# A change to a kernel

A Trainium2 kernel in raw Bass. Each change is traced through the code before it is run; then its result is given, and at the end why.

## The inputs

From the reference program:

~~~python
D_MODEL = 2048
BATCH = 1
SEQ = 256
DEPTH = 2
HEAD_DIM = 128
N_MIX_HEADS = D_MODEL // HEAD_DIM
N_ATTN_HEADS = 3 * N_MIX_HEADS // 4
N_SGU_GROUPS = N_MIX_HEADS - N_ATTN_HEADS
SGU_GROUP = HEAD_DIM
ATTN_WIDTH = N_ATTN_HEADS * HEAD_DIM
SGU_WIDTH = N_SGU_GROUPS * SGU_GROUP
MIX_IN = 3 * ATTN_WIDTH + 2 * SGU_WIDTH
CHUNK = 128
DILATED_BRANCHES = ((128, 1), (512, 4), (2048, 16))
BRANCH_BLOCK = 128
ROPE_THETA = 500000.0
ROPE_DIM = HEAD_DIM // 4
CONV_WIDTH = 3
D_FF = -(-8 * D_MODEL // (3 * 256)) * 256
N_EVEN = (DEPTH + 1) // 2
N_ODD = DEPTH // 2
EPS = 1e-6
kernel_name = "hybrid_dilated_attn_sgu_shortconv_adaln"
_drawn_inputs = setup_inputs
def setup_inputs(seed: int = 0) -> dict:
    key = jax.random.key(seed)
    ks = jax.random.split(key, 20)
    nrm = jax.random.normal
    f32 = jnp.float32
    d = D_MODEL
    x = nrm(ks[0], (BATCH, SEQ, d), f32)
    c = nrm(ks[1], (BATCH, d), f32)
    positions = (jnp.arange(SEQ, dtype=jnp.int32)[None, :]
                 + jax.random.randint(ks[2], (BATCH, 1), 0, 4096, dtype=jnp.int32))
    ada_w = nrm(ks[3], (DEPTH, d, 6 * d), f32) * (0.5 * d ** -0.5)
    ada_b = nrm(ks[4], (DEPTH, 6 * d), f32) * 0.02
    norm_mix = 1.0 + 0.02 * nrm(ks[5], (DEPTH, d), f32)
    norm_ffn = 1.0 + 0.02 * nrm(ks[6], (DEPTH, d), f32)
    ab_w_in = nrm(ks[7], (N_EVEN, d, MIX_IN), f32) * d ** -0.5
    sgu_w = nrm(ks[8], (N_EVEN, N_SGU_GROUPS, CHUNK, CHUNK), f32) * CHUNK ** -0.5
    sgu_b = 1.0 + 0.1 * nrm(ks[9], (N_EVEN, N_SGU_GROUPS, CHUNK), f32)
    ab_w_out = nrm(ks[10], (N_EVEN, ATTN_WIDTH + SGU_WIDTH, d), f32) * (ATTN_WIDTH + SGU_WIDTH) ** -0.5
    conv_w_in = nrm(ks[11], (N_ODD, d, 3 * d), f32) * d ** -0.5
    conv_w = nrm(ks[12], (N_ODD, CONV_WIDTH, d), f32) * CONV_WIDTH ** -0.5
    conv_w_out = nrm(ks[13], (N_ODD, d, d), f32) * d ** -0.5
    ffn_w_gate = nrm(ks[14], (DEPTH, d, D_FF), f32) * d ** -0.5
    ffn_w_up = nrm(ks[15], (DEPTH, d, D_FF), f32) * d ** -0.5
    ffn_w_down = nrm(ks[16], (DEPTH, D_FF, d), f32) * D_FF ** -0.5
    final_norm = 1.0 + 0.02 * nrm(ks[17], (d,), f32)
    return {"x": x, "c": c, "positions": positions, "ada_w": ada_w, "ada_b": ada_b,
            "norm_mix": norm_mix, "norm_ffn": norm_ffn, "ab_w_in": ab_w_in,
            "sgu_w": sgu_w, "sgu_b": sgu_b, "ab_w_out": ab_w_out,
            "conv_w_in": conv_w_in, "conv_w": conv_w, "conv_w_out": conv_w_out,
            "ffn_w_gate": ffn_w_gate, "ffn_w_up": ffn_w_up, "ffn_w_down": ffn_w_down,
            "final_norm": final_norm}
def setup_inputs(seed=0):
    import zlib
    import numpy as np
    out = dict(_drawn_inputs(seed))
    spreads = {}
    factors = {'norm_mix': 4.439, 'norm_ffn': 6.395, 'sgu_b': 4.6, 'final_norm': 2.832}
    for name, (base, spread) in spreads.items():
        noise = np.random.default_rng([zlib.crc32(name.encode()), seed]).standard_normal(out[name].shape)
        drawn = base * np.exp(spread * noise) if base else spread * noise
        out[name] = __import__('jax').numpy.asarray(drawn.astype(out[name].dtype))
    for name, factor in factors.items():
        out[name] = (out[name] * factor).astype(out[name].dtype)
    return out
~~~

## The kernel

This version passes the check below. Parts that the changes do not touch are left out, as marked.

~~~python
from contextlib import ExitStack
import numpy as np
import concourse.bass as bass
from concourse import mybir
F32 = mybir.dt.float32
F32R = mybir.dt.float32r
I32 = mybir.dt.int32
ALU = mybir.AluOpType
ACT = mybir.ActivationFunctionType
AX_X = mybir.AxisListType.X
P = 128
D = 2048
S = 256
KT = D // P
HEADS = 12
GROUPS = 4
D_FF = 5632
COLS = 512
SCALE = float(P) ** -0.5
EPS = 1e-6
ROPE_DIM = 32
HALF = ROPE_DIM // 2
ROPE_THETA = 500000.0
MASKED = -1e30
BRANCHES = ((128, 1), (512, 4), (2048, 16))
HALF_PI = float(np.pi / 2)
SIN_MAX = 3.1415925
TWO_PI_A = 6.28125
TWO_PI_B = round((2 * np.pi - TWO_PI_A) * 2**19) / 2**19
TWO_PI_C = 2 * np.pi - TWO_PI_A - TWO_PI_B
ROUND = 12582912.0
RAW = 8
HIGH = 6
ADA_SLOTS = 6
ADA_COLS = 1024
SH_M, SC_M, G_M, SH_F, SC_F, G_F = range(6)
U_IN, U_OUT, U_F0, U_CI, U_CO, U_F1, U_END = 0, 44, 60, 192, 240, 256, 388
PIECES = 2 * U_END
Q, K, V, SG_U, SG_V = (0, 1, 2), (3, 4, 5), (6, 7, 8), 9, 10
IN_ORDER = (0, 3, 6, 1, 4, 7, 2, 5, 8, 10, 9)
EARLY = 6
VISITS = ([(c, (0,)) for c in IN_ORDER]
          + [(c, (k,)) for k in (1, 2, 3) for c in IN_ORDER[:EARLY]]
          + [(c, (1, 2, 3)) for c in IN_ORDER[EARLY:]])
IN_UNITS = [(v, c, k) for v, (c, ks) in enumerate(VISITS) for k in ks]
LAST = {c: v for v, (c, ks) in enumerate(VISITS)}
UNIT_OF = {v: max(u for u, x in enumerate(IN_UNITS) if x[0] == v) for v in range(len(VISITS))}
VISIT_AT = {u: v for v, u in UNIT_OF.items()}
BEFORE = {v: w for v, (c, ks) in enumerate(VISITS) for w in range(v) if VISITS[w][0] == c}
SEEDED = [v for v in BEFORE if len(VISITS[v][1]) == 1]
KEPT = {c: n for n, c in enumerate((0, 3, 1, 4, 2, 5, 9, 10))}
FIRST_OF = {k: min(u for u, x in enumerate(IN_UNITS) if x[2] == k) for k in range(4)}
G_OUT = len(VISITS)
CHUNKS = 11
HALVES = (range(0, 6), range(6, 11))
FEED_UNITS = 12 * CHUNKS
F_VISITED = 4
F_UNITS = [(k, c, w) for k in range(4) for c in range(F_VISITED) for w in range(2)]
GROUP_UNITS = ([len(ks) for c, ks in VISITS] + 4 * [4] + len(F_UNITS) * [1] + (12 - 2 * F_VISITED) * [4] + 4 * [6]
# ... lines 60 to 62 left out
G_CI = G_F0 + 30 + 6 * F_VISITED
G_CO, G_F1 = G_CI + 12, G_CI + 16
GROUP_END = [sum(GROUP_UNITS[:g + 1]) - 1 for g in range(len(GROUP_UNITS))]
OUT_UNITS = ([(n, k) for ks in ((0, 1), (3, 2)) for n in range(2) for k in ks]
             + [(n, k) for n in range(2, 4) for k in range(4)])
OUT_LAST = {n: u for u, (n, k) in enumerate(OUT_UNITS)}
GROUP_END[G_OUT:G_OUT + 4] = [U_OUT + OUT_LAST[n] for n in range(4)]
CLOSING = {2 * u + 1: g for g, u in enumerate(GROUP_END)}
USED_TO = [0]
for _v in range(PIECES):
    USED_TO.append(USED_TO[-1] + (_v not in CLOSING))
def visited(f, c):
    return f == 0 and c < F_VISITED
def gate_group(f, c):
    if f:
        return G_F1 + 2 * c + (4 if c >= 6 else 0)
    if c < F_VISITED:
        return G_F0 + 6 * F_VISITED + 2 * c
    return G_F0 + 6 * F_VISITED + 2 * c + (4 if c >= 6 else 0)
def chunk_frames(f, half):
    at = [{}, {}, {}]
    for i, c in enumerate(half):
        first = 6 * F_VISITED + 2 * c
        for d, n in zip(at, (first, first + 1, first + 3) if visited(f, c) else (8 * i + 3, 8 * i + 7, 8 * i + 9)):
            d[n] = c
    return at
ADA = ([(0, SH_M, q) for q in range(4)] + [(0, G_M, n) for n in range(2)]
       + [(0, SH_F, q) for q in range(4)] + [(0, G_F, n) for n in range(2)]
       + [(1, w, n) for w in (SC_M, SH_M, SC_F, G_M, SH_F, G_F) for n in range(2)])
QUARTERS = 4
QUARTER_OF = {j: (k, q) for k, w in ((0, SH_M), (1, SH_F)) for q in range(4) for j in (ADA.index((0, w, q)),)}
GATES = ((0, G_M), (0, G_F), (1, G_M), (1, G_F))
OPS = [(j, k) for j in range(len(ADA)) for k in range(KT)]
ANGLES_AT, TRIG_AT = 3, 5
REDUCE_AT = {9: 1, 15: 2, 21: 3}
def is_row(j):
    return ADA[j][1] in (G_M, G_F)
def cols_done(layer, which, n):
    return COLS_BEFORE[ADA.index((layer, which, n)), 0] + 1
def rows_done(layer, which, n):
    return ROWS_BEFORE[ADA.index((layer, which, n)), 1] + 1
def norm_mod(k, layer, which, q):
    return cols_done(layer, which, q // 2 if k > 1 else q)
def norm_gain(k, q):
    return 8 + 2 * (k - 2) + q // 2 + 1 if k > 1 else 4 * k + q + 1
ADA_PACE = ((-1, KT), (8, 32), (20, 64), (U_F0 - 1, 130), (U_F0 + 17, 160), (U_F0 + 42, 192), (U_F1 + 14, 384), (U_END, 384))
def ada_to(u):
    for (u0, a0), (u1, a1) in zip(ADA_PACE, ADA_PACE[1:]):
        if u <= u1:
            return a0 + (a1 - a0) * (max(u, u0) - u0) // (u1 - u0)
SCORE_UNIT = (28, 29, 30, 33, 34, 35, 36, 37, 38, 39, 41, 42)
SCORE_AT = {u: n for n, u in enumerate(SCORE_UNIT)}
QK_TURNS = ((26, 0, 0, 0), (28, 0, 1, 0), (27, 0, 0, 1), (29, 0, 1, 1), (30, 1, 0, 0), (32, 1, 1, 0),
            (34, 1, 0, 1), (35, 1, 1, 1), (36, 2, 0, 0), (37, 2, 1, 0), (38, 2, 0, 1), (40, 2, 1, 1))
QK_TURNS = tuple(sorted(QK_TURNS))
QK_AT = {u: [b for b, q in enumerate(QK_TURNS) if q[0] == u] for u in range(46)}
QK_INDEX = {q[1:]: b for b, q in enumerate(QK_TURNS)}
BOUNDARY = [u + d for u in (U_F0, U_CI, U_F1) for d in (-2, -1, 0, 1)]
ADA_REDUCE = {}
for j in range(QUARTERS, len(ADA)):
    u = next(u for u in range(U_END) if ada_to(u) > OPS.index((j, KT - 1))) + 2
    free = [v for v in range(u, U_END) if v - 4 not in SCORE_UNIT and v not in BOUNDARY]
    ADA_REDUCE[j] = tuple(free[:2]) if is_row(j) else tuple(free[:1])
F_TURNS = {max(ADA_REDUCE[j][0], U_F0 + q + 1): q for j, (k, q) in QUARTER_OF.items() if k and q}
ADA_AT = {u: [(j, n) for j, at in ADA_REDUCE.items() for n, v in enumerate(at) if v == u] for u in range(U_END)}
REDUCED = [(q, 0) for q in range(QUARTERS)] + [r for u in range(U_END) for r in ADA_AT[u]]
RED_INDEX = {r: n for n, r in enumerate(REDUCED)}
ROWS_BEFORE = {r: sum(is_row(j) for j, n in REDUCED[:i]) for i, r in enumerate(REDUCED)}
COLS_BEFORE = {r: i - ROWS_BEFORE[r] for i, r in enumerate(REDUCED)}
RES = ([(G_OUT + n, n, t, n == 3) for n in range(4) for t in range(2)]
# ... lines 133 to 137 left out
RES_GATE = ((0, G_M), (0, G_F), (0, G_F), (1, G_M), (1, G_F), (1, G_F))
R_OUT, R_F0, R_CO, R_F1 = 0, 8, 24, 32
BY_VE = [sum(r[3] for r in RES[:i]) for i in range(len(RES) + 1)]
BY_POOL = [i - BY_VE[i] for i in range(len(RES) + 1)]
NORM_RES = (None, R_OUT, R_F0 + 8, R_CO, R_F1 + 8)
NORM_OF = {r: k for k in range(1, 5) for r in range(NORM_RES[k], NORM_RES[k] + 8)}
SCALED_VE = [(1, 0), (1, 1)] + [(k, i) for k in (2, 3) for i in (0, 2)]
SCALED_SA = [(k, i) for k in range(4) for i in range(8) if (k, i) not in SCALED_VE]
TURN_BANKS = ((4, 5, 6), (4, 5, 6), (4, 5, 6), (4, 5, 6))
TURNS = 2 * [[(t, q) for q in range(4) for t in range(2)]] + 3 * [((0, 0), (0, 1), (1, 0), (1, 1), (0, 2), (1, 2), (0, 3), (1, 3))]
def reduced_by(u):
    done = [is_row(j) for v in range(u + 1) for j, n in ADA_AT[v]]
    return sum(done), len(done) - sum(done)
def heads_by(u):
    return sum(v + 4 <= u for v in SCORE_UNIT)
def acc_bank(g, t):
    return 2 * (g % 2) + t
def mod_column(layer, which, n):
    return 6 * KT * layer + KT * which + n
def decoder_kernel(nc, x_in, c_col, pos, ada_w, ada_b, g_mix, g_ffn, w_in, sgu_w, sgu_b, w_out,
                   conv_in, conv_w, conv_out, ff_gate, ff_up, ff_down, g_fin, freq_in, ident_in,
                   mask_in, out):
    with ExitStack() as ctx:
        def sb(name, shape, dt=F32):
            return ctx.enter_context(nc.sbuf_tensor(name, shape, dt))
        def sems(names):
            return [ctx.enter_context(nc.semaphore(n)) for n in names.split()]
        ARENA = 68
        sb("arena", [P, ARENA * 256])
        base = nc.sbuf_base - ARENA * 1024
        def at(name, kb, shape, dt=F32):
            return nc.alloc_sbuf_tensor_at(name, [P, *shape], dt, offset=base + kb * 1024)
# ... lines 170 to 195 left out
        final = nc.alloc_sbuf_tensor_at("final", [P, 8, COLS], F32, offset=nc.sbuf_base - KT * 2 * S * 4)
        raw = sb("raw", [P, RAW, 2, COLS])
        wlo = nc.alloc_sbuf_tensor_at("wlo", [P, RAW, 2, COLS], F32R, offset=nc.sbuf_base - RAW * 2 * COLS * 4)
        whi = [sb(f"whi{s}", [P, 2, COLS], F32R) for s in range(HIGH)]
        ada = sb("ada", [P, ADA_SLOTS, ADA_COLS])
        acc = sb("acc", [P, 2, ADA_COLS])
        grow = sb("grow", [P, D])
        tmp = sb("tmp", [P, 2, COLS])
        junk = sb("junk", [P, COLS], mybir.dt.bfloat16)
        warm = sb("warm", [P, 4])
        mod = sb("mod", [P, 12 * KT])
        adab = sb("adab", [P, 12 * KT])
        gain = sb("gain", [P, 4, KT])
        gsc = sb("gsc", [P, KT])
        cact = sb("cact", [P, KT])
        cwt = sb("cwt", [P, 3, KT])
        eps = sb("eps", [P, 2])
        ones = sb("ones", [P, P])
        ident = sb("ident", [P, P])
        sgub = sb("sgub", [P, GROUPS])
        freq = sb("freq", [P, HALF])
        posi = sb("posi", [P, 2], I32)
        posf = sb("posf", [P, 2])
        ang, turns, angc = (sb(n, [P, 2, HALF]) for n in ("ang", "turns", "angc"))
        cosf = sb("cosf", [P, 2, ROPE_DIM])
        sinf = sb("sinf", [P, 2, ROPE_DIM])
        ss = sb("ss", [P, 2, 4])
        ms, std, rstd = (sb(n, [P, 2]) for n in ("ms", "std", "rstd"))
        mx, nmx, den, rden = (sb(n, [P, HEADS, 2]) for n in ("mx", "nmx", "den", "rden"))
        ps = ctx.enter_context(nc.psum_tensor("ps", [P, 8, COLS], F32))
        Q_BANK, S_BANK, P_BANK, O_BANK, ADA_BANK = 4, 5, 6, 7, 7
# ... lines 227 to 230 left out
        hi_ready, lo_ready, piece_used = sems("hi_ready lo_ready piece_used")
        acc_done = sems("acc_done0 acc_done1")
        acc_free = sems("acc_free0 acc_free1 acc_free2 acc_free3")
        ada_step, ada_init, red_done, mod_done, row_done = sems("ada_step ada_init red_done mod_done row_done")
        pool_const, tril_ready, cact_ready, ang_step, trig_ready = sems(
            "pool_const tril_ready cact_ready ang_step trig_ready")
        x_pool, x_ve, sq_done, ms_ready, std_ready, rstd_ready, gsc_ready = sems(
            "x_pool x_ve sq_done ms_ready std_ready rstd_ready gsc_ready")
        xn_ready, turned, hf_ready, hf_ve, h_hi, h_ready = sems("xn_ready turned hf_ready hf_ve h_hi h_ready")
        rope_step, rope_ready, qk_turned, qk_copied = sems("rope_step rope_ready qk_turned qk_copied")
        sc_done, sc_used, mx_done, nmx_ready, e_done, rden_done, p_ready = sems(
            "sc_done sc_used mx_done nmx_ready e_done rden_done p_ready")
        pt_done, pt_copied, o_done, o_hi, o_ready = sems("pt_done pt_copied o_done o_hi o_ready")
        seeded, = sems("seeded")
        gelu_ready, mix_done, gated_ready, sg_turned, sg_hi, sg_ready = sems(
            "gelu_ready mix_done gated_ready sg_turned sg_hi sg_ready")
        y_turned, tap0, tap1, conv_ready = sems("y_turned tap0 tap1 conv_ready")
        gb_turned, cv_ready, cv_hi, cv_done = sems("gb_turned cv_ready cv_hi cv_done")
        act_turned, act_hi, act_ready = sems("act_turned act_hi act_ready")
        gained, out_ready, out_act = sems("gained out_ready out_act")
        N_CONST = 10
        def consumed(engine, v):
            if v in CLOSING:
                engine.wait_ge(acc_done[1], CLOSING[v] + 1)
            else:
                engine.wait_ge(piece_used, USED_TO[v + 1])
        def summed(engine, a):
            j, k = OPS[a]
            engine.wait_ge(ada_step, KT * j + k + 1)
        def scaled(engine, k, i):
            if (k, i) in SCALED_VE:
                engine.wait_ge(hf_ve, 4 * SCALED_VE.index((k, i)) + 4)
            else:
                engine.wait_ge(hf_ready, 4 * SCALED_SA.index((k, i)) + 4)
        def columns_of(v, j):
            layer, which, n = ADA[j]
            if j in QUARTER_OF:
                return v[:, :].rearrange("p (w f) -> p w f", f=KT)[:, which:which + 2, 4 * n:4 * n + 4]
            col = mod_column(layer, which, 8 * n)
            return v[:, col:col + 8]
        def kept_of(c, t):
            return kept[:, KEPT[c], t, :] if c in KEPT else vtok[:, t, COLS * (c - 6):COLS * (c - 5)]
        def fkept_of(c, w):
            return fkept[:, 2 * (2 - c) + w] if c < 3 else fkept3[:, w]
        def whole(engine, c):
            for t in range(2):
                freed(engine, LAST[c], t)
        def freed(engine, g, t):
            engine.wait_ge(acc_free[acc_bank(g, t)], g // 2 + 1)
        def rows(w):
            return w.rearrange("(t p) n -> p t n", p=P)
        def layer_rows(w):
            return w.rearrange("l (t p) n -> l p t n", p=P)
        ada_v, gate_v, up_v, down_v = (layer_rows(w) for w in (ada_w, ff_gate, ff_up, ff_down))
        w_in_v, w_out_v, conv_in_v, conv_out_v = (rows(w) for w in (w_in, w_out, conv_in, conv_out))
        def piece_of(v, k, n):
            return v[:, 2 * k:2 * k + 2, COLS * n:COLS * n + COLS]
# ... lines 288 to 322 left out
            def load_piece(v):
                if v >= RAW:
                    consumed(sp, v - RAW)
                sp.dma_start(raw[:, v % RAW], next(where)).then_inc(raw_loaded[v % RAW], 16)
# ... lines 327 to 364 left out
        def _(pool):
            def rope(i, kind):
# ... lines 367 to 377 left out
                pool.wait_ge(rope_step, 3 * n + 3)
                nc.gpsimd.tensor_tensor(zz, ra[:, :, :, :], rb[:, :, :, :], ALU.add).then_inc(rope_ready, 1)
                pool.wait_ge(rope_ready, n + 1)
            def residual(r):
                g, n, t, on_ve = RES[r]
                freed(pool, g, t)
                xs = x[:, t, COLS * n:COLS * n + COLS]
                nc.gpsimd.tensor_tensor(xs, xs, tmp[:, r % 2, :], ALU.add).then_inc(x_pool, 1)
            nc.gpsimd.memset(ones[:, :], 1.0).then_inc(pool_const, 1)
            nc.gpsimd.memset(eps[:, :], EPS).then_inc(pool_const, 1)
            pool.wait_ge(const_loaded, 16 * N_CONST)
            nc.gpsimd.affine_select(out=wst[:, :, :], in_=wst[:, :, :], compare_op=ALU.is_ge, fill=0.0, base=0,
# ... lines 390 to 403 left out
        def _(sa):
            def hi_piece(v):
                if v >= HIGH:
                    consumed(sa, v - HIGH)
                sa.wait_ge(raw_loaded[v % RAW], 16 * (v // RAW + 1))
                nc.scalar.activation(whi[v % HIGH][:, :, :], raw[:, v % RAW], ACT.Copy).then_inc(hi_ready, 1)
            def hi_next(u, half):
                if 2 * (u + 2) + half < PIECES:
                    hi_piece(2 * (u + 2) + half)
            def keep_row(u):
                for j, n in ADA_AT[u]:
                    if is_row(j):
                        half = ADA[j][2]
                        gate = GATES.index(ADA[j][:2])
                        if gate:
                            g = RES[(R_OUT, R_F0 + 8, R_CO)[gate - 1] + 7][0]
                            freed(sa, g, 1)
                        sa.wait_ge(red_done, RED_INDEX[j, n] + 1)
                        col = ADA_COLS * half + COLS * n
                        nc.scalar.activation(grow[:, col:col + COLS], ps[:, ADA_BANK, :], ACT.Copy).then_inc(row_done, 1)
            def evict(dst, g, t, func=ACT.Copy):
                sa.wait_ge(acc_done[t], g + 1)
                nc.scalar.activation(dst, ps[:, acc_bank(g, t), :], func).then_inc(acc_free[acc_bank(g, t)], 1)
            def seed(src, g, t, before):
                freed(sa, before, t)
                freed(sa, g - 2, t)
                nc.scalar.activation(ps[:, acc_bank(g, t), :], src, ACT.Copy).then_inc(seeded, 1)
            def square_of(s, n, t):
                if s:
                    sa.wait_ge(sq_done, s)
                nc.scalar.activation(junk[:, :], x[:, t, COLS * n:COLS * n + COLS], ACT.Square,
                                     accum_out=ss[:, t, n:n + 1]).then_inc(sq_done, 1)
            def square(r):
                g, n, t, on_ve = RES[r]
                if on_ve:
                    sa.wait_ge(x_ve, BY_VE[r + 1])
                else:
                    sa.wait_ge(x_pool, BY_POOL[r + 1])
                square_of(8 * NORM_OF[r] + r % 8, n, t)
            def norm_std(k, t):
                sa.wait_ge(ms_ready, 2 * k + t + 1)
                nc.scalar.activation(std[:, t:t + 1], ms[:, t:t + 1], ACT.Sqrt, bias=eps[:, 0:1], scale=1.0 / D)\
                    .then_inc(std_ready, 1)
            def norm_xn(k, i):
                t, q = TURNS[k][i]
                sa.wait_ge(rstd_ready, 2 * k + t + 1)
                if i >= 3:
                    sa.wait_ge(turned, 8 * k + i - 2)
                nc.scalar.activation(xns[k][:, i % 3, :], x[:, t, COLS * q:COLS * q + COLS], ACT.Identity,
                                     scale=rstd[:, t:t + 1]).then_inc(xn_ready, 1)
            def norm_scaled(k, i, layer, sh):
                t, q = TURNS[k][i]
                sa.wait_ge(turned, 8 * k + i + 1)
                sa.wait_ge(gsc_ready, norm_gain(k, q))
                sa.wait_ge(mod_done, norm_mod(k, layer, sh, q))
                if 8 * k + i >= 3:
                    sa.wait_ge(h_ready, 8 * k + i - 2)
                for m in range(4):
                    f = 4 * q + m
                    col = mod_column(layer, sh, f)
                    nc.scalar.activation(hfs[k][:, i % 3, P * m:P * m + P], ps[:, TURN_BANKS[k][i % len(TURN_BANKS[k])], P * m:P * m + P], ACT.Identity,
                                         bias=mod[:, col:col + 1], scale=gsc[:, f:f + 1]).then_inc(hf_ready, 1)
            def norm_hi(k, i):
                t, q = TURNS[k][i]
                scaled(sa, k, i)
                nc.scalar.activation(h[:, 4 * q:4 * q + 4, P * t:P * t + P],
                                     hfs[k][:, i % 3, :].rearrange("p (m t) -> p m t", m=4), ACT.Copy).then_inc(h_hi, 1)
            def head_hi(n):
                m = SCORE_AT.get(n - 4)
                if m is not None:
                    sa.wait_ge(o_done, m + 1)
                    nc.scalar.activation(mixed[:, m, 0:S], ps[:, O_BANK, 0:S], ACT.Copy).then_inc(o_hi, 1)
            def norm_quarter(q):
                for i in (2 * q, 2 * q + 1):
                    norm_scaled(0, i, 0, SH_M)
                    norm_hi(0, i)
                for i in (2 * q + 3, 2 * q + 4):
                    if i < 8:
                        norm_xn(0, i)
            def keep_visit(v, t):
                if v not in BEFORE or v in SEEDED:
                    evict(kept_of(VISITS[v][0], t), v, t)
                if v + 2 < G_OUT and v + 2 in SEEDED:
                    seed(kept_of(VISITS[v + 2][0], t), v + 2, t, BEFORE[v + 2])
# ... lines 488 to 569 left out
                                r = (R_F0, R_F1)[f] + 8 + 2 * ((n - nu) // nd - 1)
                                square(r)
                                square(r + 1)
                    u += nu + 4 * nd
            sa.wait_ge(c_loaded, 16)
            nc.scalar.activation(cact[:, :], cact[:, :], ACT.Silu).then_inc(cact_ready, 1)
            for dst, src in ((freq[:, :], freq_in), (posi[:, :], pos), (adab[:, :], ada_b), (gain[:, 0:2, :], g_mix),
                             (gain[:, 2:4, :], g_ffn), (cwt[:, :, :], conv_w), (ident[:, :], ident_in),
                             (mask[:, :], mask_in), (wst[:, :, :], sgu_w), (sgub[:, :], sgu_b)):
                sa.dma_start(dst, src).then_inc(const_loaded, 16)
            sa.wait_ge(pool_const, 2)
            sa.wait_ge(x_loaded, 16)
            for n in range(4):
# ... lines 583 to 593 left out
            for n in range(46):
# ... lines 595 to 617 left out
                for b in QK_AT[n]:
# ... lines 619 to 622 left out
                    nc.scalar.activation(qkT[:, kind, 2 * p:2 * p + 2, :],
                                         ps[:, Q_BANK, :].rearrange("p (h t) -> p h t", h=2), ACT.Copy).then_inc(qk_copied, 1)
                m = SCORE_AT.get(n - 2)
                if m is not None:
                    sa.wait_ge(pt_done, m + 1)
                    if m >= 2:
                        sa.wait_ge(o_done, m - 1)
                    nc.scalar.activation(probT[:, m % 2, :], ps[:, P_BANK, 0:3 * P], ACT.Copy).then_inc(pt_copied, 1)
                head_hi(n)
                m = SCORE_AT.get(n)
# ... lines 633 to 637 left out
                if n == 45:
                    for p in range(2):
                        sa.wait_ge(sg_turned, p + 1)
                        nc.scalar.activation(mixed[:, HEADS + 2 * p:HEADS + 2 * p + 2, 0:S],
                                             ps[:, 6 - p, :].rearrange("p (g t) -> p g t", g=2), ACT.Copy).then_inc(sg_hi, 1)
                if n in REDUCE_AT:
                    norm_quarter(REDUCE_AT[n])
# ... lines 645 to 706 left out
        def _(ve):
            def lo_piece(v):
                ve.wait_ge(hi_ready, v + 1)
                nc.vector.tensor_tensor(wlo[:, v % RAW], raw[:, v % RAW], whi[v % HIGH][:, :, :].bitcast(F32),
                                        ALU.subtract).then_inc(lo_ready, 1)
            def lo_next(u, half):
                if 2 * (u + 2) + half < PIECES:
                    lo_piece(2 * (u + 2) + half)
            def ada_op(a):
                j, k = OPS[a]
                layer, which, n = ADA[j]
                to, src, c = acc[:, j % 2, :], ada[:, a % ADA_SLOTS, :], cact[:, k:k + 1]
                if k == 0 and j >= 2:
                    ve.wait_ge(red_done, RED_INDEX[j - 2, int(is_row(j - 2))] + 1)
                if k == 0 and is_row(j):
                    col = mod_column(layer, which, 8 * n)
                    nc.vector.tensor_tensor(to.rearrange("p (m q) -> p m q", m=8),
                                            ident[:, :].unsqueeze(1).to_broadcast([P, 8, P]),
                                            adab[:, col:col + 8].unsqueeze(2).to_broadcast([P, 8, P]), ALU.mult)\
                        .then_inc(ada_init, 1)
                    ve.wait_ge(ada_init, sum(is_row(i) for i in range(j)) + 1)
                ve.wait_ge(ada_loaded[a % ADA_SLOTS], 16 * (a // ADA_SLOTS + 1))
                if k == 0 and not is_row(j):
                    nc.vector.tensor_scalar(to, src, c, None, ALU.mult).then_inc(ada_step, 1)
                else:
                    if k:
                        ve.wait_ge(ada_step, KT * j + k)
                    nc.vector.scalar_tensor_tensor(out=to, in0=src, scalar=c, in1=to, op0=ALU.mult, op1=ALU.add)\
                        .then_inc(ada_step, 1)
            def ada_ops(u):
                for a in range(ada_to(u - 1), ada_to(u)):
                    ada_op(a)
            def keep_cols(j):
                ve.wait_ge(red_done, RED_INDEX[j, 0] + 1)
                of = ps[:, ADA_BANK, COLS - 8:COLS]
                if j in QUARTER_OF:
                    of = of.rearrange("p (w f) -> p w f", w=2)
                nc.vector.tensor_tensor(columns_of(mod, j), of, columns_of(adab, j), ALU.add).then_inc(mod_done, 1)
            def keep_mod(u):
                for j, n in ADA_AT[u]:
                    if not is_row(j):
                        keep_cols(j)
                        if j in QUARTER_OF:
                            quarter_gain(j)
            def quarter_gain(j):
                k, q = QUARTER_OF[j]
                col = mod_column(0, ADA[j][1] + 1, 4 * q)
                ve.wait_ge(mod_done, cols_done(*ADA[j]))
                nc.vector.scalar_tensor_tensor(out=gsc[:, 4 * q:4 * q + 4], in0=mod[:, col:col + 4], scalar=1.0,
                                               in1=gain[:, 2 * k, 4 * q:4 * q + 4], op0=ALU.add, op1=ALU.mult)\
                    .then_inc(gsc_ready, 1)
            def scale_gain(layer, sc, n, of):
                ve.wait_ge(mod_done, cols_done(layer, sc, n))
                col = mod_column(layer, sc, 8 * n)
                nc.vector.scalar_tensor_tensor(out=gsc[:, 8 * n:8 * n + 8], in0=mod[:, col:col + 8], scalar=1.0,
                                               in1=gain[:, of, 8 * n:8 * n + 8], op0=ALU.add, op1=ALU.mult)\
                    .then_inc(gsc_ready, 1)
            def mean(k, t):
                ve.wait_ge(sq_done, 8 * k + 6 + t + 1)
                nc.vector.tensor_reduce(ms[:, t:t + 1], ss[:, t, :], AX_X, ALU.add).then_inc(ms_ready, 1)
            def inverse(k, t):
                ve.wait_ge(std_ready, 2 * k + t + 1)
                nc.vector.reciprocal(rstd[:, t:t + 1], std[:, t:t + 1]).then_inc(rstd_ready, 1)
            def norm_lo(k, i):
                t, q = TURNS[k][i]
                hi = h[:, 4 * q:4 * q + 4, P * t:P * t + P]
                src = hfs[k][:, i % 3, :].rearrange("p (m t) -> p m t", m=4)
                if k:
                    scaled(ve, k, i)
                    nc.vector.tensor_copy(hi, src).then_inc(h_hi, 1)
                ve.wait_ge(h_hi, 8 * k + i + 1)
                nc.vector.tensor_tensor(h[:, 4 * q:4 * q + 4, S + P * t:S + P * t + P], src, hi.bitcast(F32),
                                        ALU.subtract).then_inc(h_ready, 1)
            def norm_scaled(k, i, layer, sh):
                t, q = TURNS[k][i]
                ve.wait_ge(turned, 8 * k + i + 1)
                ve.wait_ge(gsc_ready, norm_gain(k, q))
                ve.wait_ge(mod_done, norm_mod(k, layer, sh, q))
                for m in range(4):
                    f = 4 * q + m
                    col = mod_column(layer, sh, f)
                    nc.vector.tensor_scalar(hfs[k][:, i % 3, P * m:P * m + P],
                                            ps[:, TURN_BANKS[k][i % len(TURN_BANKS[k])], P * m:P * m + P],
                                            gsc[:, f:f + 1], mod[:, col:col + 1], ALU.mult, ALU.add).then_inc(hf_ve, 1)
            def norm(k, layer, sh, of, u):
                scale_gain(layer, sh + 1, 0, of)
                scale_gain(layer, sh + 1, 1, of)
# ... lines 794 to 821 left out
            def residual(r):
                g, n, t, on_ve = RES[r]
                layer, which = RES_GATE[r // 8]
                ve.wait_ge(acc_done[t], g + 1)
                ve.wait_ge(row_done, rows_done(layer, which, n // 2))
                if r >= 2 and RES[r - 2][3]:
                    ve.wait_ge(x_ve, BY_VE[r - 1])
# ... lines 829 to 832 left out
                if on_ve:
                    freed(ve, g, t)
                    ve.wait_ge(x_pool, BY_POOL[r])
                    xs = x[:, t, COLS * n:COLS * n + COLS]
                    nc.vector.tensor_tensor(xs, xs, tmp[:, r % 2, :], ALU.add).then_inc(x_ve, 1)
            def norm_first(u):
                lo_next(u - 2, 0)
# ... lines 840 to 893 left out
            def head_lo(n):
                m = SCORE_AT.get(n - 4)
                if m is not None:
                    ve.wait_ge(o_hi, m + 1)
                    nc.vector.tensor_tensor(mixed[:, m, S:2 * S], ps[:, O_BANK, 0:S], mixed[:, m, 0:S].bitcast(F32),
                                            ALU.subtract).then_inc(o_ready, 1)
            def add_visit(v):
                for t in range(2):
                    of = kept_of(VISITS[v][0], t)
                    ve.wait_ge(acc_done[t], v + 1)
                    freed(ve, BEFORE[v], t)
                    nc.vector.tensor_tensor(of, ps[:, acc_bank(v, t), :], of, ALU.add).then_inc(acc_free[acc_bank(v, t)], 1)
            def angle(n, ins):
                ins.then_inc(ang_step, 1)
                ve.wait_ge(ang_step, n)
# ... lines 909 to 939 left out
            for n in range(46):
# ... lines 941 to 975 left out
                if n == 45:
                    for p in range(2):
                        k = HEADS + 2 * p
                        ve.wait_ge(sg_hi, p + 1)
                        nc.vector.tensor_tensor(mixed[:, k:k + 2, S:2 * S],
                                                ps[:, 6 - p, :].rearrange("p (g t) -> p g t", g=2),
                                                mixed[:, k:k + 2, 0:S].bitcast(F32), ALU.subtract).then_inc(sg_ready, 1)
                keep_mod(n)
                ada_ops(n)
# ... lines 985 to 1059 left out
            def store(t, n):
                to, r = final[:, 4 * t + n, :], rstd[:, t:t + 1]
                if n < 3:
                    ve.wait_ge(gained, 3 * t + n + 1)
                    nc.vector.tensor_scalar(to, to, r, None, ALU.mult).then_inc(out_ready, 1)
                else:
                    nc.vector.scalar_tensor_tensor(out=to, in0=x[:, t, COLS * n:COLS * n + COLS], scalar=r,
                                                   in1=gfin[:, COLS * n:COLS * n + COLS], op0=ALU.mult, op1=ALU.mult)\
                        .then_inc(out_ready, 1)
# ... lines 1069 to 1081 left out
        def _(pe):
            def half_unit(u, g, t, first, last, of, k0, half):
                v = 2 * u + half
                on = g in SEEDED
# ... lines 1086 to 1096 left out
                if last and half == 1:
                    ins.then_inc(acc_done[t], 1)
                elif t == 1:
                    ins.then_inc(piece_used, 1)
            def begin(g, t):
                if g in SEEDED:
                    pe.wait_ge(seeded, 2 * SEEDED.index(g) + t + 1)
                elif g >= 2:
                    freed(pe, g - 2, t)
            def unit(u, g, n, nu, of, ready=None, value=None, k0=None):
                for half in range(2):
                    for t in range(2):
                        if n == 0 and half == 0:
                            begin(g, t)
                        if ready is not None and half == 0:
                            pe.wait_ge(ready, value(t))
                        half_unit(u, g, t, n == 0 and g not in SEEDED, n == nu - 1, of, 4 * n if k0 is None else k0, half)
            def tokens_unit(u, g, t, n, nu, of, k0=None, between=None):
                if n == 0:
                    begin(g, t)
                for half in range(2):
                    half_unit(u, g, t, n == 0, n == nu - 1, of, 4 * n if k0 is None else k0, half)
                    if half == 0 and between is not None:
                        norm_turn(*between)
            def last_units(u, g, nu, of, k=None):
                for t in range(2):
                    for d in range(2):
                        tokens_unit(u + d, g, t, nu - 2 + d, nu, of, None, (k, 0) if k and t and d else None)
            def ready_sums(j, n):
                summed(pe, OPS.index((j, KT - 1)))
                if COLS_BEFORE[j, n]:
                    pe.wait_ge(mod_done, COLS_BEFORE[j, n])
                if ROWS_BEFORE[j, n]:
                    pe.wait_ge(row_done, ROWS_BEFORE[j, n])
                return acc[:, j % 2, :]
            def reduce_cols(j):
                sums = ready_sums(j, 0)
                for n in range(8):
                    ins = nc.tensor.matmul(ps[:, ADA_BANK, COLS - 8 + n:COLS - 7 + n], sums[:, P * n:P * n + P],
                                           ones[:, 0:1], start=True, stop=True)
                ins.then_inc(red_done, 1)
            def reduce_row(j, n):
                sums = ready_sums(j, n)
                nc.tensor.matmul(ps[:, ADA_BANK, :], ones[:, :], sums[:, COLS * n:COLS * n + COLS],
                                 start=True, stop=True).then_inc(red_done, 1)
            def reduce_ada(u):
                for j, n in ADA_AT[u]:
                    if heads_by(u):
                        pe.wait_ge(o_ready, min(HEADS, heads_by(u)))
                    if is_row(j):
                        reduce_row(j, n)
                    else:
                        reduce_cols(j)
            def turn(to, src):
                return nc.tensor.transpose(to, src, ident[:, :])
            def norm_turn(k, i):
                pe.wait_ge(xn_ready, 8 * k + i + 1)
                banks = TURN_BANKS[k]
                if i >= len(banks):
                    scaled(pe, k, i - len(banks))
                for m in range(4):
                    ins = turn(ps[:, banks[i % len(banks)], P * m:P * m + P], xns[k][:, i % 3, P * m:P * m + P])
                ins.then_inc(turned, 1)
            def norm_units(k, u, g):
                norm_turn(k, 1)
# ... lines 1162 to 1176 left out
            def feed(f, u0):
                u = u0
                for half in HALVES:
                    nd, nu = len(half), 8 * len(half)
                    silu_at, prod_at, turn_at = chunk_frames(f, half)
                    for n in range(nu + 4 * nd):
# ... lines 1183 to 1207 left out
                        if f == 0 or u + n >= u0 + 4:
# ... lines 1209 to 1211 left out
                            if n in turn_at:
                                c = turn_at[n]
                                for t in range(2):
# ... lines 1215 to 1218 left out
                                    for m in range(4):
                                        ins = turn(ps[:, 4 + t, P * m:P * m + P], prod[:, t, P * m:P * m + P])
                                    ins.then_inc(act_turned, 1)
                            reduce_ada(u + n)
                    u += nu + 4 * nd
            def out_unit(n):
                m, k = OUT_UNITS[n]
                ks = [q for i, q in OUT_UNITS if i == m]
                ready, value = None, HEADS
                if m == 0:
                    ready = sg_ready if k == 3 else o_ready
                    value = 2 if k == 3 else 4 * k + 4
                unit(U_OUT + n, G_OUT + m, ks.index(k), 4, mixed, ready, lambda t: value, 4 * k)
            def heads_out(n):
                m = SCORE_AT.get(n - 4)
                if m is not None:
# ... lines 1235 to 1238 left out
                    if rows:
                        pe.wait_ge(row_done, rows)
                    pe.wait_ge(mod_done, QUARTERS + cols)
                    whole(pe, V[m // 4])
                    nc.tensor.matmul(ps[:, O_BANK, 0:S], vtok[:, 0, P * m:P * m + P], probT[:, m % 2, 0:S],
                                     start=True, stop=False)
                    nc.tensor.matmul(ps[:, O_BANK, P:S], vtok[:, 1, P * m:P * m + P], probT[:, m % 2, S:3 * P],
                                     start=False, stop=True).then_inc(o_done, 1)
            pe.wait_ge(pool_const, 2)
            pe.wait_ge(const_loaded, 16 * N_CONST)
            norm_turn(0, 0)
            reduce_cols(0)
            norm_turn(0, 1)
            for n in range(46):
# ... lines 1253 to 1263 left out
                for b in QK_AT[n]:
# ... lines 1265 to 1270 left out
                    for m in range(2):
                        for t in range(2):
                            col = P * (2 * p + m)
                            ins = turn(ps[:, Q_BANK, S * m + P * t:S * m + P * t + P], kept[:, KEPT[(Q, K)[kind][i]], t, col:col + P])
                    ins.then_inc(qk_turned, 1)
                m = SCORE_AT.get(n)
                if m is not None:
# ... lines 1278 to 1285 left out
                if m is not None:
# ... lines 1287 to 1289 left out
                    for q in range(3):
                        ins = turn(ps[:, P_BANK, P * q:P * q + P], prob[:, m % 2, P * q:P * q + P])
                    ins.then_inc(pt_done, 1)
                heads_out(n)
                if n == 44:
                    pe.wait_ge(tril_ready, 1)
                    pe.wait_ge(sc_used, HEADS)
                    pe.wait_ge(qk_copied, len(QK_TURNS))
                    pe.wait_ge(gelu_ready, 1)
                    for t in range(2):
# ... lines 1300 to 1365 left out
def mask_constant():
    dist = np.arange(S)[:, None] - np.arange(S)[None, :]
    count = sum((dist >= 0) & (dist % d == 0) & (dist // d <= w // d) for w, d in BRANCHES)
    m = np.where(count > 0, np.log(np.maximum(count, 1)), MASKED).astype(np.float32)
    return np.concatenate([m[:P, :P], m[P:]], axis=1)
def rope_constant():
    freq = (np.float32(ROPE_THETA) ** (-np.arange(0, ROPE_DIM, 2, dtype=np.float32) / np.float32(ROPE_DIM)))
    return np.broadcast_to(freq.astype(np.float32), (P, HALF))
def kernel(**inputs):
# ... lines 1375 to 1377 left out
    def columns(v):
        return np.moveaxis(v.reshape(*v.shape[:-1], -1, P), -1, 0)
# ... lines 1380 to 1404 left out
    aps = {k: nc.dram_tensor(k, v.shape, mybir.dt.from_np(v.dtype), kind="ExternalInput").ap()
           for k, v in arrays.items()}
    out = nc.dram_tensor("out", (S, D), F32, kind="ExternalOutput").ap()
# ... lines 1408 to 1411 left out
~~~

## The check

Each version is built for the chip and then run in the instruction-level simulator with its race detector on. The run must end, and the outputs must be finite and agree with the reference within bounds. A version can fail by a data race, a semaphore race, a deadlock, NaN or inf, wrong values, a read of memory that it has not written, or a refusal by the build. The simulator fills memory that was never written with NaN and refuses most reads of bytes that still belong to an earlier tile. The race detector takes semaphore waits and drains, with what follows from them, as order. Queue order serves between TensorE's matmuls and transposes, except in the row-tile case below; on another engine it does not order a compute instruction's write after an earlier compute instruction's read, whatever the distance. It also counts as data races, when nothing orders them, two engines on one PSUM bank and 32-partition quadrant, reads included; two matmuls from different row tiles of one tiling mode into one bank and quadrant; and two Pool instructions in which different Q7 cores both read or both write the same 16 partitions, the cores being counted from each operand's start partition. A wait on an engine's compute instruction covers its earlier compute instructions. Most reads of SBUF or PSUM bytes last written under another tensor's name are refused, padding included.

## Change 1, to the kernel above

~~~diff
--- before.py
+++ after.py
@@ -97,8 +97,11 @@
 REDUCE_AT = {9: 1, 15: 2, 21: 3}
 def is_row(j):
     return ADA[j][1] in (G_M, G_F)
+def halves(j):
+    return 1 if j in QUARTER_OF else 2
 def cols_done(layer, which, n):
-    return COLS_BEFORE[ADA.index((layer, which, n)), 0] + 1
+    j = ADA.index((layer, which, n))
+    return COLS_BEFORE[j, halves(j) - 1] + 1
 def rows_done(layer, which, n):
     return ROWS_BEFORE[ADA.index((layer, which, n)), 1] + 1
 def norm_mod(k, layer, which, q):
@@ -121,8 +124,8 @@
 ADA_REDUCE = {}
 for j in range(QUARTERS, len(ADA)):
     u = next(u for u in range(U_END) if ada_to(u) > OPS.index((j, KT - 1))) + 2
-    free = [v for v in range(u, U_END) if v - 4 not in SCORE_UNIT and v not in BOUNDARY]
-    ADA_REDUCE[j] = tuple(free[:2]) if is_row(j) else tuple(free[:1])
+    free = [v for v in range(u, U_END) if v - 4 not in SCORE_UNIT and v not in BOUNDARY and not (is_row(j) and v - 4 in BOUNDARY)]
+    ADA_REDUCE[j] = tuple(free[:halves(j)])
 F_TURNS = {max(ADA_REDUCE[j][0], U_F0 + q + 1): q for j, (k, q) in QUARTER_OF.items() if k and q}
 ADA_AT = {u: [(j, n) for j, at in ADA_REDUCE.items() for n, v in enumerate(at) if v == u] for u in range(U_END)}
 REDUCED = [(q, 0) for q in range(QUARTERS)] + [r for u in range(U_END) for r in ADA_AT[u]]
@@ -199,7 +202,9 @@
         whi = [sb(f"whi{s}", [P, 2, COLS], F32R) for s in range(HIGH)]
         ada = sb("ada", [P, ADA_SLOTS, ADA_COLS])
         acc = sb("acc", [P, 2, ADA_COLS])
+        acc_low = nc.alloc_sbuf_tensor_at("acc_low", [P, 2, ADA_COLS], F32R, offset=nc.sbuf_base - 2 * ADA_COLS * 4)
         grow = sb("grow", [P, D])
+        grow_high = nc.alloc_sbuf_tensor_at("grow_high", [P, D], F32R, offset=nc.sbuf_base - D * 4)
         tmp = sb("tmp", [P, 2, COLS])
         junk = sb("junk", [P, COLS], mybir.dt.bfloat16)
         warm = sb("warm", [P, 4])
@@ -210,13 +215,15 @@
         cact = sb("cact", [P, KT])
         cwt = sb("cwt", [P, 3, KT])
         eps = sb("eps", [P, 2])
-        ones = sb("ones", [P, P])
+        ones_r = sb("ones_r", [P, P], F32R)
+        ones = nc.alloc_sbuf_tensor_at("ones", [P, P], F32, offset=nc.sbuf_base - P * 4)
         ident = sb("ident", [P, P])
         sgub = sb("sgub", [P, GROUPS])
         freq = sb("freq", [P, HALF])
         posi = sb("posi", [P, 2], I32)
         posf = sb("posf", [P, 2])
         ang, turns, angc = (sb(n, [P, 2, HALF]) for n in ("ang", "turns", "angc"))
+        csum = nc.alloc_sbuf_tensor_at("csum", [P, 4], F32, offset=nc.sbuf_base - 2 * HALF * 4)
         cosf = sb("cosf", [P, 2, ROPE_DIM])
         sinf = sb("sinf", [P, 2, ROPE_DIM])
         ss = sb("ss", [P, 2, 4])
@@ -234,6 +241,7 @@
         ada_step, ada_init, red_done, mod_done, row_done = sems("ada_step ada_init red_done mod_done row_done")
         pool_const, tril_ready, cact_ready, ang_step, trig_ready = sems(
             "pool_const tril_ready cact_ready ang_step trig_ready")
+        ones_ready, row_hi, row_lo = sems("ones_ready row_hi row_lo")
         x_pool, x_ve, sq_done, ms_ready, std_ready, rstd_ready, gsc_ready = sems(
             "x_pool x_ve sq_done ms_ready std_ready rstd_ready gsc_ready")
         xn_ready, turned, hf_ready, hf_ve, h_hi, h_ready = sems("xn_ready turned hf_ready hf_ve h_hi h_ready")
@@ -241,7 +249,7 @@
         sc_done, sc_used, mx_done, nmx_ready, e_done, rden_done, p_ready = sems(
             "sc_done sc_used mx_done nmx_ready e_done rden_done p_ready")
         pt_done, pt_copied, o_done, o_hi, o_ready = sems("pt_done pt_copied o_done o_hi o_ready")
-        seeded, = sems("seeded")
+        seeded, cols_summed = sems("seeded cols_summed")
         gelu_ready, mix_done, gated_ready, sg_turned, sg_hi, sg_ready = sems(
             "gelu_ready mix_done gated_ready sg_turned sg_hi sg_ready")
         y_turned, tap0, tap1, conv_ready = sems("y_turned tap0 tap1 conv_ready")
@@ -264,10 +272,14 @@
                 engine.wait_ge(hf_ready, 4 * SCALED_SA.index((k, i)) + 4)
         def columns_of(v, j):
             layer, which, n = ADA[j]
-            if j in QUARTER_OF:
-                return v[:, :].rearrange("p (w f) -> p w f", f=KT)[:, which:which + 2, 4 * n:4 * n + 4]
-            col = mod_column(layer, which, 8 * n)
-            return v[:, col:col + 8]
+            return v[:, :].rearrange("p (w f) -> p w f", f=KT)[:, which:which + 2, 4 * n:4 * n + 4]
+        def half_columns(v, j, n):
+            layer, which, q = ADA[j]
+            col = mod_column(layer, which, 8 * q + 4 * n)
+            return v[:, col:col + 4]
+        def row_columns(j, n):
+            first = ADA_COLS * ADA[j][2] + COLS * n
+            return slice(first, first + COLS)
         def kept_of(c, t):
             return kept[:, KEPT[c], t, :] if c in KEPT else vtok[:, t, COLS * (c - 6):COLS * (c - 5)]
         def fkept_of(c, w):
@@ -408,19 +420,25 @@
                 sa.wait_ge(raw_loaded[v % RAW], 16 * (v // RAW + 1))
                 nc.scalar.activation(whi[v % HIGH][:, :, :], raw[:, v % RAW], ACT.Copy).then_inc(hi_ready, 1)
             def hi_next(u, half):
+                if half:
+                    row_high_part(u)
                 if 2 * (u + 2) + half < PIECES:
                     hi_piece(2 * (u + 2) + half)
-            def keep_row(u):
-                for j, n in ADA_AT[u]:
+            def row_high_part(u):
+                for j, n in ADA_AT.get(u + 1, ()):
                     if is_row(j):
-                        half = ADA[j][2]
                         gate = GATES.index(ADA[j][:2])
                         if gate:
                             g = RES[(R_OUT, R_F0 + 8, R_CO)[gate - 1] + 7][0]
                             freed(sa, g, 1)
+                        summed(sa, OPS.index((j, KT - 1)))
+                        nc.scalar.activation(grow_high[:, row_columns(j, n)], acc[:, j % 2, COLS * n:COLS * n + COLS],
+                                             ACT.Copy).then_inc(row_hi, 1)
+            def keep_row(u):
+                for j, n in ADA_AT[u]:
+                    if is_row(j):
                         sa.wait_ge(red_done, RED_INDEX[j, n] + 1)
-                        col = ADA_COLS * half + COLS * n
-                        nc.scalar.activation(grow[:, col:col + COLS], ps[:, ADA_BANK, :], ACT.Copy).then_inc(row_done, 1)
+                        nc.scalar.activation(grow[:, row_columns(j, n)], ps[:, ADA_BANK, :], ACT.Copy).then_inc(row_done, 1)
             def evict(dst, g, t, func=ACT.Copy):
                 sa.wait_ge(acc_done[t], g + 1)
                 nc.scalar.activation(dst, ps[:, acc_bank(g, t), :], func).then_inc(acc_free[acc_bank(g, t)], 1)
@@ -573,6 +591,8 @@
                     u += nu + 4 * nd
             sa.wait_ge(c_loaded, 16)
             nc.scalar.activation(cact[:, :], cact[:, :], ACT.Silu).then_inc(cact_ready, 1)
+            sa.wait_ge(pool_const, 1)
+            nc.scalar.activation(ones_r[:, :], ones[:, :], ACT.Copy).then_inc(ones_ready, 1)
             for dst, src in ((freq[:, :], freq_in), (posi[:, :], pos), (adab[:, :], ada_b), (gain[:, 0:2, :], g_mix),
                              (gain[:, 2:4, :], g_ffn), (cwt[:, :, :], conv_w), (ident[:, :], ident_in),
                              (mask[:, :], mask_in), (wst[:, :, :], sgu_w), (sgub[:, :], sgu_b)):
@@ -710,6 +730,8 @@
                 nc.vector.tensor_tensor(wlo[:, v % RAW], raw[:, v % RAW], whi[v % HIGH][:, :, :].bitcast(F32),
                                         ALU.subtract).then_inc(lo_ready, 1)
             def lo_next(u, half):
+                if half:
+                    row_low_part(u)
                 if 2 * (u + 2) + half < PIECES:
                     lo_piece(2 * (u + 2) + half)
             def ada_op(a):
@@ -717,7 +739,7 @@
                 layer, which, n = ADA[j]
                 to, src, c = acc[:, j % 2, :], ada[:, a % ADA_SLOTS, :], cact[:, k:k + 1]
                 if k == 0 and j >= 2:
-                    ve.wait_ge(red_done, RED_INDEX[j - 2, int(is_row(j - 2))] + 1)
+                    ve.wait_ge(red_done, RED_INDEX[j - 2, halves(j - 2) - 1] + 1)
                 if k == 0 and is_row(j):
                     col = mod_column(layer, which, 8 * n)
                     nc.vector.tensor_tensor(to.rearrange("p (m q) -> p m q", m=8),
@@ -736,18 +758,32 @@
             def ada_ops(u):
                 for a in range(ada_to(u - 1), ada_to(u)):
                     ada_op(a)
+            def row_low_part(u):
+                for j, n in ADA_AT.get(u + 1, ()):
+                    if is_row(j):
+                        ve.wait_ge(row_hi, ROWS_BEFORE[j, n] + 1)
+                        nc.vector.tensor_tensor(acc_low[:, j % 2, COLS * n:COLS * n + COLS],
+                                                acc[:, j % 2, COLS * n:COLS * n + COLS], grow_high[:, row_columns(j, n)].bitcast(F32),
+                                                ALU.subtract).then_inc(row_lo, 1)
             def keep_cols(j):
                 ve.wait_ge(red_done, RED_INDEX[j, 0] + 1)
-                of = ps[:, ADA_BANK, COLS - 8:COLS]
-                if j in QUARTER_OF:
-                    of = of.rearrange("p (w f) -> p w f", w=2)
+                of = ps[:, ADA_BANK, COLS - 8:COLS].rearrange("p (w f) -> p w f", w=2)
                 nc.vector.tensor_tensor(columns_of(mod, j), of, columns_of(adab, j), ALU.add).then_inc(mod_done, 1)
+            def keep_turned(j, n):
+                ve.wait_ge(red_done, RED_INDEX[j, n] + 1)
+                nc.vector.tensor_reduce(csum[:, :], ps[:, ADA_BANK, :].rearrange("p (m q) -> p m q", m=4), AX_X, ALU.add)\
+                    .then_inc(cols_summed, 1)
+                ve.wait_ge(cols_summed, COLS_BEFORE[j, n] - len(QUARTER_OF) + 1)
+                nc.vector.tensor_tensor(half_columns(mod, j, n), csum[:, :], half_columns(adab, j, n), ALU.add)\
+                    .then_inc(mod_done, 1)
+                ve.wait_ge(mod_done, COLS_BEFORE[j, n] + 1)
             def keep_mod(u):
                 for j, n in ADA_AT[u]:
-                    if not is_row(j):
+                    if j in QUARTER_OF:
                         keep_cols(j)
-                        if j in QUARTER_OF:
-                            quarter_gain(j)
+                        quarter_gain(j)
+                    elif not is_row(j):
+                        keep_turned(j, n)
             def quarter_gain(j):
                 k, q = QUARTER_OF[j]
                 col = mod_column(0, ADA[j][1] + 1, 4 * q)
@@ -1135,18 +1171,29 @@
                     ins = nc.tensor.matmul(ps[:, ADA_BANK, COLS - 8 + n:COLS - 7 + n], sums[:, P * n:P * n + P],
                                            ones[:, 0:1], start=True, stop=True)
                 ins.then_inc(red_done, 1)
+            def turn_cols(j, n):
+                sums = ready_sums(j, n)
+                for m in range(4):
+                    col = COLS * n + P * m
+                    ins = turn(ps[:, ADA_BANK, P * m:P * m + P], sums[:, col:col + P])
+                ins.then_inc(red_done, 1)
             def reduce_row(j, n):
-                sums = ready_sums(j, n)
-                nc.tensor.matmul(ps[:, ADA_BANK, :], ones[:, :], sums[:, COLS * n:COLS * n + COLS],
-                                 start=True, stop=True).then_inc(red_done, 1)
+                ready_sums(j, n)
+                pe.wait_ge(ones_ready, 1)
+                pe.wait_ge(row_lo, ROWS_BEFORE[j, n] + 1)
+                nc.tensor.matmul(ps[:, ADA_BANK, :], ones_r[:, :], grow_high[:, row_columns(j, n)], start=True, stop=False)
+                nc.tensor.matmul(ps[:, ADA_BANK, :], ones_r[:, :], acc_low[:, j % 2, COLS * n:COLS * n + COLS],
+                                 start=False, stop=True).then_inc(red_done, 1)
             def reduce_ada(u):
                 for j, n in ADA_AT[u]:
                     if heads_by(u):
                         pe.wait_ge(o_ready, min(HEADS, heads_by(u)))
                     if is_row(j):
                         reduce_row(j, n)
+                    elif j in QUARTER_OF:
+                        reduce_cols(j)
                     else:
-                        reduce_cols(j)
+                        turn_cols(j, n)
             def turn(to, src):
                 return nc.tensor.transpose(to, src, ident[:, :])
             def norm_turn(k, i):
~~~

### Trace

1. Hunks in order.
- `halves(j)` is added (1 for a quarter, else 2), and `cols_done` uses it.
- `ADA_REDUCE` gives non-quarter columns two frames and keeps rows away from frames where `v - 4 in BOUNDARY`.
- `acc_low` (F32R) is placed on the bytes of `acc`, and `grow_high` (F32R) on `grow`.
- `ones_r` (F32R, [128,128]) becomes the allocated tensor, and `ones` (F32) is placed on its bytes. `csum` [128,4] is placed on `angc`.
- Semaphores `ones_ready`, `row_hi`, `row_lo`, `cols_summed` are added.
- `columns_of` serves quarters only; `half_columns` and `row_columns` are new.
- ScalarE: `row_high_part` goes into `hi_next`, `keep_row` loses its `freed` wait, and one activation `ones` to `ones_r` is added.
- VectorE: `row_low_part`, `keep_turned`, and a new index in the `ada_op` wait.
- TensorE: `turn_cols` (four transposes into bank 7), and `reduce_row` as two F32R matmuls.

2. Frames and counts. `ADA` has 24 entries: j 0..3 quarters, 4..5 G_M rows, 6..9 quarters, 10..11 G_F rows, 12..23 layer 1. `QUARTER_OF` has 8 entries. Non-quarter columns begin at j = 12, after all quarters in OPS order. For the first turned half `COLS_BEFORE` is 8, so `cols_summed` is awaited at 8 - 8 + 1 = 1; the second half gives 2. The last columns are the second half of j = 21 (SH_F, n = 1): 8 quarters plus 8 column entries of two halves make 24 increments, and `COLS_BEFORE` is 23, so the wait is 16. `cols_summed` has 16 increments. The count holds.

3. `cols_done(1, SC_M, 0)` now takes `COLS_BEFORE[12, 1] + 1` = 10, after both halves. A quarter takes index 0. `ada_op` waits `RED_INDEX[j - 2, halves(j - 2) - 1] + 1`: for j = 2, `halves(0) - 1` = 0 and (0, 0) is in `REDUCED`; for j = 14, (12, 1) is there as well. No missing key.

4. `acc_low` on `acc`. Could a half be read under the wrong name? For row j = 4, n = 0, SA reads `acc[:, 0, 0:512]`, then VE reads the same range and writes `acc_low` there. PE reads only `acc_low` for that range. For n = 1, `acc[:, 0, 512:1024]` is still under `acc`. `ready_sums` merely returns a slice for a row; `reduce_row` drops it. When j + 2 starts, the init or `tensor_scalar` writes all 1024 columns under `acc` after the `red_done` wait. Names stay in agreement.

5. `grow_high` on `grow`. SA writes `grow_high`, and VE and PE read it. Then `keep_row` overwrites as `grow` after `red_done`, and residuals read `grow` after `row_done`. For a new gate, SA waits `freed(sa, g, 1)` before the first write, moved from `keep_row` to the earlier frame. The residual lines that read `grow` are partly left out. The VE low part waits `row_hi` at `ROWS_BEFORE + 1`, incremented once per row half, and PE waits `row_lo` likewise.

6. Is the earlier frame late enough for the sums? Ops of j finish issue in a frame u0 with `ada_to(u0)` beyond the last op, and the reduction is at u0 + 2 or later. `row_high_part(u)` handles frame u + 1, so it is called at u0 + 1 or later, after VE's `ada_ops(u0)`. The `hi_next` call sites within the feed and norm loops are partly left out, so no cycle can be formed from printed lines.

7. Legality. TensorE takes F32R by F32R in both matmuls; the producers `activation` and `tensor_tensor` write F32R outputs. The pair is start=True then start=False over the same bank 7, 512 columns, one group. `turn_cols` writes four separate 128-column fp32 transposes; nothing accumulates across them, and the Trainium skill's PSUM page says a clear touches only the bits, not the data. `tensor_reduce` reads one PSUM tensor and writes SBUF. Four small views and 0 net new bytes raise no space matter: every new name sits on bytes already allocated.

8. `csum` on `angc`. `csum` is written by `tensor_reduce` before each read, and `cols_summed` orders the two. The angles end at `TRIG_AT` = 5; the first turned column is far later, behind many `hi_ready` waits on SA. The tail wait on `mod_done` orders the next `csum` write after the previous read.

9. `ones` on `ones_r`. Writers: Pool runs `memset(ones[:, :], 1.0)`; SA waits `pool_const` 1, reads `ones`, and runs `activation(ones_r[:, :], ones[:, :], ACT.Copy)`. From then on all 512 bytes of each partition are last written under the name `ones_r`. Which readers use `ones` afterwards? `reduce_cols` still contains the operand `ones[:, 0:1]`, unchanged, and is used for all eight quarters.

10. Order of that read against the write. Before `reduce_cols(0)` PE has run `pe.wait_ge(const_loaded, 16 * N_CONST)` and `norm_turn(0, 0)`, which waits `xn_ready` 1. That increment comes from an SA activation placed after the `ones_r` one in SA's program, and a wait on an engine's compute instruction covers its earlier compute instructions. So the `ones_r` write is ordered before the read: no data race, but the read certainly finds the bytes under `ones_r`.

11. Does anything rewrite `ones` in between? The Pool memset is the only printed writer of that name and is placed before the SA copy by `pool_const`. The values are still 1.0, yet the check refuses most reads of bytes last written under another tensor's name. The first matmul of `reduce_cols(0)`, n = 0, reads `ones[:, 0:1]` and meets that refusal on every schedule. The old code had no second name on these bytes.

12. Weighing. The counts, the accumulator alias, the row alias and `csum` hold in the printed lines; the `hi_next` call sites stay unseen. The certain fault is the read of `ones` in `reduce_cols(0)` after `ones_r` took its bytes, met before the first frame of the input loop and before any row reduction. The forecast is a refused read of bytes that belong to another tensor.

Verdict before the run: it reads memory that it has not written, or goes out of bounds (chance of passing: 10 in 100).

### Result

The version read memory that it had not written, or went out of bounds.

~~~text
RuntimeError: Attempt to read data for sbuf tensor ones_79 (id: 60) accessed memory that's potentially conflicting with
  - ones_r (line 165, 
~~~

## Trying a fix

Steps 9 to 11 found it: the message's reader `ones_79` is likely the `ones[:, 0:1]` operand in `reduce_cols`, its conflicting owner `ones_r`; the text is cut after `line 165`. That operand must go by the owning name; separate bytes would cost space. No second printed late reader of `ones` exists.

~~~diff
--- before.py
+++ after.py
@@ -1168,7 +1168,8 @@
             def reduce_cols(j):
                 sums = ready_sums(j, 0)
+                pe.wait_ge(ones_ready, 1)
                 for n in range(8):
                     ins = nc.tensor.matmul(ps[:, ADA_BANK, COLS - 8 + n:COLS - 7 + n], sums[:, P * n:P * n + P],
-                                           ones[:, 0:1], start=True, stop=True)
+                                           ones_r[:, 0:1].bitcast(F32), start=True, stop=True)
                 ins.then_inc(red_done, 1)
             def turn_cols(j, n):
~~~

The operand now reads `ones_r` by its own name as fp32, as VectorE already reads `whi` and `grow_high`, and 1.0 is unchanged. `ones_ready` rises once, early on ScalarE, behind only Pool's first memset and `c_loaded`, so the added wait closes no cycle. No bytes are added. What remains is a fault hidden behind the first: a left-out reader of `ones`, or the partly unseen `hi_next` and `lo_next` call sites. A pass is likelier than not. Chance of passing: 77 in 100.

The patched version passed the check.

The run confirms that the naming was what the check refused, though the patched version was not run on a chip. The patch only quiets the check: the matmul reads the same 1.0 from the same bytes, now as `ones_r`. No run tested `pe.wait_ge(ones_ready, 1)` alone; it likely repeats an order that `xn_ready` already gives. No part of the change is given up, and the printed lines show no other place to mend.

## Why change 1 failed

The check's rule decides the case: most reads of bytes last written under another tensor's name are refused, and this one was. In the earlier kernel `ones` was a tensor of its own, and its only printed writer was Pool, so no printed later write changed the owner. Only the checker objects: the copy stores 1.0 over 1.0, so a chip would read the same value by either name (not run).

The trace in hindsight. The forecast was right, and by the right cause. Steps 9 to 11 decided it: the writers of the bytes were listed by name, then the unchanged reader was found. Step 10 leans on the first `norm_xn` calls, which are left out. Step 7 is wrong in two details about space: `acc_low` and `grow_high` are not small, at 8 KiB a partition each, and `ones_r` is itself allocated, in the place of `ones`. Its total of no new bytes holds. Steps 5 and 6 left the residual lines and the `hi_next` call sites open. The pass of the patched version, which keeps those lines, settles for this check that no cycle or race arises there.

To carry over. When a change lays a second tensor name over existing bytes and writes them under that name, list every reader of either name and check whether the last write before it, on the bytes that it reads, went by the other name, even if the values are identical.
